# A change to a kernel

A Trainium2 kernel in Tile. Each change is traced through the code before it is run; then its result is given, and at the end why.

## The inputs

From the reference program:

~~~python
D_MODEL = 1024
BATCH = 1
SEQ = 1024
DEPTH = 1
D_MIX = D_MODEL
EPS = 1e-6
NEG = -1e30
FORCE = 1e6
F_FLOOR = 1e-30
NSA_HEADS = 8
NSA_KV_GROUPS = 2
NSA_HD = 64
CMP_LEN = 32
CMP_STRIDE = 16
CMP_HID = 256
SEL_BLOCK = 64
SEL_TOPK = 16
SEL_QBLOCK = 32
WINDOW = 512
WIN_QBLOCK = 128
HG_HEADS = 4
HG_DK = 128
HG_DV = 128
HG_CHUNK = 64
D_FF = 2752
NSA_WIDTH = NSA_HEADS * NSA_HD
HG_WIDTH = HG_HEADS * HG_DV
KV_W = NSA_KV_GROUPS * NSA_HD
IN_SIZES = (NSA_WIDTH, KV_W, KV_W, KV_W, KV_W, KV_W, KV_W, NSA_HEADS * 3,
            HG_HEADS * HG_DK, HG_HEADS * HG_DK, HG_WIDTH, HG_WIDTH)
IN_COLS = sum(IN_SIZES)
IN_SPLITS = tuple(int(v) for v in np.cumsum(IN_SIZES)[:-1])
kernel_name = "hymba_nsa_hgrn2_macaron_alibi"
_drawn_inputs = setup_inputs
def setup_inputs(seed: int = 0) -> dict:
    key = jax.random.key(seed)
    ks = jax.random.split(key, 20)
    nrm = lambda k, shape, s: jax.random.normal(k, shape, jnp.float32) * s
    gain = lambda k, shape: 1.0 + 0.02 * jax.random.normal(k, shape, jnp.float32)
    L = DEPTH
    return {
        "x": jax.random.normal(ks[0], (BATCH, SEQ, D_MODEL), jnp.float32),
        "ffn1_norm": gain(ks[1], (L, D_MODEL)),
        "ffn1_w_gu": nrm(ks[2], (L, D_MODEL, 2 * D_FF), D_MODEL ** -0.5),
        "ffn1_w_down": nrm(ks[3], (L, D_FF, D_MODEL), D_FF ** -0.5),
        "mix_norm": gain(ks[4], (L, D_MODEL)),
        "w_in": nrm(ks[5], (L, D_MODEL, IN_COLS), D_MODEL ** -0.5),
        "cmp_pos_k": nrm(ks[6], (L, CMP_LEN, NSA_HD), 0.02),
        "cmp_pos_v": nrm(ks[7], (L, CMP_LEN, NSA_HD), 0.02),
        "cmp_k_w1": nrm(ks[8], (L, CMP_LEN * NSA_HD, CMP_HID), (CMP_LEN * NSA_HD) ** -0.5),
        "cmp_k_w2": nrm(ks[9], (L, CMP_HID, NSA_HD), CMP_HID ** -0.5),
        "cmp_v_w1": nrm(ks[10], (L, CMP_LEN * NSA_HD, CMP_HID), (CMP_LEN * NSA_HD) ** -0.5),
        "cmp_v_w2": nrm(ks[11], (L, CMP_HID, NSA_HD), CMP_HID ** -0.5),
        "hgrn_lower_bound": nrm(ks[12], (L, HG_HEADS * HG_DK), 0.1),
        "hgrn_out_norm": gain(ks[13], (L, HG_DV)),
        "w_out": nrm(ks[14], (L, D_MIX, D_MODEL), D_MIX ** -0.5),
        "ffn2_norm": gain(ks[15], (L, D_MODEL)),
        "ffn2_w_gu": nrm(ks[16], (L, D_MODEL, 2 * D_FF), D_MODEL ** -0.5),
        "ffn2_w_down": nrm(ks[17], (L, D_FF, D_MODEL), D_FF ** -0.5),
        "final_norm": gain(ks[18], (D_MODEL,)),
    }
def setup_inputs(seed=0):
    import zlib
    import numpy as np
    out = dict(_drawn_inputs(seed))
    spreads = {}
    factors = {'ffn1_norm': 5.719,
     'mix_norm': 4.62,
     'cmp_pos_k': 200.0,
     'cmp_pos_v': 200.0,
     'hgrn_out_norm': 19.886,
     'ffn2_norm': 21.707,
     'final_norm': 24.589}
    for name, (base, spread) in spreads.items():
        noise = np.random.default_rng([zlib.crc32(name.encode()), seed]).standard_normal(out[name].shape)
        drawn = base * np.exp(spread * noise) if base else spread * noise
        out[name] = __import__('jax').numpy.asarray(drawn.astype(out[name].dtype))
    for name, factor in factors.items():
        out[name] = (out[name] * factor).astype(out[name].dtype)
    return out
~~~

## The kernel

This version passes the check below. Parts that the changes do not touch are left out, as marked.

~~~python
import math
from contextlib import ExitStack
import numpy as np
import concourse.bass as bass
import concourse.tile as tile
from concourse import mybir
F32 = mybir.dt.float32
F32R = mybir.dt.float32r
I32 = mybir.dt.int32
U8 = mybir.dt.uint8
BF = mybir.dt.bfloat16
AF = mybir.ActivationFunctionType
OP = mybir.AluOpType
PSUM = bass.MemoryType.PSUM
DRAM = bass.MemoryType.DRAM
S, D, FF = 1024, 1024, 2752
NT = S // 128
KT = D // 128
EPS = 1e-6
MAGIC = float(0x5F3759DF)
def gu_cols(j):
    n = min(128, FF - j * 128)
    return [(j * 128, j * 128 + n), (FF + j * 128, FF + j * 128 + n)]
GU = {j: gu_cols(j) for j in range(22)}
WIN = {"c": [(512, 768)], "v": [(896, 1024), (1152, 1304)], "k": [(768, 896), (1024, 1152)]}
# ... lines 26 to 28 left out
TILED = {"ffn1_w_gu": GU, "w_in": WIN, "ffn2_w_gu": GU}
def offsets(spec):
    at, o = {}, 0
    for k, cols in spec.items():
        n = sum(b - a for a, b in cols)
        at[k] = o, n
        o += n * D
    return at
def tiled(w, spec):
    out = []
    for cols in spec.values():
        t = np.concatenate([w[:, a:b] for a, b in cols], axis=1)
        out.append(t.reshape(KT, 128, -1).transpose(1, 0, 2).reshape(-1))
    return np.concatenate(out)
def layout(inputs):
    a = {k: np.asarray(v) for k, v in inputs.items()}
    for k, spec in TILED.items():
        a[k] = tiled(a[k][0], spec)
    a["xt"] = a["x"][0].T.copy()
    a["gt"] = np.concatenate([a[k][0].reshape(KT, 128).T for k in ("ffn1_norm", "mix_norm", "ffn2_norm")], axis=1)
    for k in ("ffn1_norm", "mix_norm", "ffn2_norm"):
        del a[k]
    return {k: np.ascontiguousarray(v) for k, v in a.items()}
class Net:
    def __init__(self, tc, ins, out):
        self.tc, self.nc, self.i, self.out = tc, tc.nc, ins, out
        self.n = 0
        self.off = {k: offsets(spec) for k, spec in TILED.items()}
    def wsrc(self, name, key):
        o, n = self.off[name][key]
        return self.i[name][o:o + n * D].rearrange("(p k c) -> p k c", p=128, k=KT)
    def nm(self, s):
        self.n += 1
        return f"{s}_{self.n}"
    def consts(self, ctx):
        tc, nc = self.tc, self.nc
        c = self.cp = ctx.enter_context(tc.tile_pool(name="const", bufs=1))
        it = c.tile([128, 128], F32, name="iota")
        nc.gpsimd.iota(it[:], pattern=[[1, 128]], base=0, channel_multiplier=-1,
                       allow_small_or_imprecise_dtypes=True)
        self.jp = it
        self.ident = c.tile([128, 128], F32, name="ident")
        nc.vector.tensor_scalar(self.ident[:], it[:], 0.0, None, op0=OP.is_equal)
    def load_gain(self, ap):
        self.gb = self.cp.tile([128, D], F32, name=self.nm("gb"), tag="gb")
        self.nc.sync.dma_start(out=self.gb[:], in_=ap.to_broadcast([128, D]))
    def load_gains_t(self):
        self.gt = self.cp.tile([128, 3 * KT], F32, name="gt")
        self.nc.scalar.dma_start(out=self.gt[:], in_=self.i["gt"])
    def banks(self, ctx, **tags):
        self.ps = ctx.enter_context(self.tc.tile_pool(name=self.nm("ps"), bufs=1, space=PSUM, reuse_waits="tile"))
        self.tags = tags
    def bank(self, tag="a"):
        return self.ps.tile([128, 512], F32, name=self.nm("b"), tag=tag, bufs=self.tags[tag])
    def split(self, hi, lo, src, hi_eng="pool", lo_eng="dve"):
        nc = self.nc
        if hi_eng == "pool":
            nc.gpsimd.tensor_scalar(out=hi, in0=src, scalar1=1.0, scalar2=1.0, op0=OP.mult, op1=OP.mult)
        else:
            nc.scalar.activation(out=hi, in_=src, func=AF.Copy)
        eng = nc.gpsimd if lo_eng == "pool" else nc.vector
        eng.tensor_tensor(out=lo, in0=src, in1=hi.bitcast(F32), op=OP.subtract)
    def mm3(self, ps, wh, wl, xh, xl, first, last):
        mm = self.nc.tensor.matmul
        mm(ps, wh, xh, start=first, stop=False)
        mm(ps, wh, xl, start=False, stop=False)
        mm(ps, wl, xh, start=False, stop=last)
    def rsqrt(self, pool, ss, n, count, tag):
        nc = self.nc
        t = pool.tile([128, 4 * n], F32, name=self.nm(tag), tag=tag, bufs=4)
        v, u, y, a = (t[:, i * n:(i + 1) * n] for i in range(4))
        nc.vector.tensor_scalar(out=v, in0=ss, scalar1=1.0 / count, scalar2=EPS, op0=OP.mult, op1=OP.add)
        nc.vector.tensor_scalar(out=y.bitcast(I32), in0=v.bitcast(I32), scalar1=-0.5, scalar2=MAGIC,
                                op0=OP.mult, op1=OP.add)
        nc.vector.tensor_scalar(out=u, in0=v, scalar1=-0.5, scalar2=None, op0=OP.mult)
        for _ in range(3):
            if n == 1:
                nc.vector.scalar_tensor_tensor(out=a, in0=y, scalar=y, in1=u, op0=OP.mult, op1=OP.mult)
            else:
                nc.vector.tensor_tensor(out=a, in0=y, in1=y, op=OP.mult)
                nc.vector.tensor_tensor(out=a, in0=a, in1=u, op=OP.mult)
            nc.vector.scalar_tensor_tensor(out=y, in0=a, scalar=1.5, in1=y, op0=OP.add, op1=OP.mult)
        return y
    def normT(self, pool, xh, xl, h, half, tag, gi, each=False):
        nc = self.nc
        ss = pool.tile([128, 4], F32, name=self.nm("ss4"), tag="ss4", bufs=2)
        xs, r = [], []
        for i in range(4):
            junk = pool.tile([128, D], BF, name=self.nm("jk"), tag="jk", bufs=1)
            nc.scalar.activation(out=junk[:], in_=h[half * 4 + i][:], func=AF.Square, accum_out=ss[:, i:i + 1])
            if each:
                r.append(self.rsqrt(pool, ss[:, i:i + 1], 1, D, "rs"))
        if not each:
            y = self.rsqrt(pool, ss[:], 4, D, "rs4")
            r = [y[:, i:i + 1] for i in range(4)]
        for i in range(4):
            xn = pool.tile([128, D], F32, name=self.nm("xn"), tag="xn", bufs=4)
            nc.vector.tensor_scalar(xn[:], h[half * 4 + i][:], r[i], None, op0=OP.mult)
            xs.append(xn)
        for kt in range(KT):
            b = self.bank(tag)
            for i in range(4):
                nc.tensor.transpose(b[:, i * 128:(i + 1) * 128], xs[i][:, kt * 128:(kt + 1) * 128], self.ident[:])
            g = self.gt[:, gi * KT + kt:gi * KT + kt + 1]
            hi = xh[kt // 2][half][:, kt % 2, :]
            nc.scalar.activation(out=hi, in_=b[:], func=AF.Copy, scale=g)
            nc.vector.scalar_tensor_tensor(out=xl[kt // 2][half][:, kt % 2, :], in0=b[:], scalar=g,
                                           in1=hi.bitcast(F32), op0=OP.mult, op1=OP.subtract)
    def normR(self, pool, h, half, ones, R, hr):
        nc = self.nc
        ss = pool.tile([128, 4], F32, name=self.nm("ss4"), tag="ss4", bufs=2)
        for i in range(4):
            junk = pool.tile([128, D], BF, name=self.nm("jk"), tag="jk", bufs=1)
            nc.scalar.activation(out=junk[:], in_=h[half * 4 + i][:], func=AF.Square, accum_out=ss[:, i:i + 1])
        y = self.rsqrt(pool, ss[:], 4, D, "rs4")
        b = self.bank("b")
        for i in range(4):
            dg = pool.tile([128, 128], F32, name=self.nm("dg"), tag="dg", bufs=2)
            nc.vector.tensor_scalar(dg[:], self.ident[:], y[:, i:i + 1], None, op0=OP.mult)
            nc.tensor.matmul(b[:, i * 128:(i + 1) * 128], ones, dg[:], start=True, stop=True)
        nc.scalar.activation(out=R[:, half * 512:half * 512 + 512], in_=b[:], func=AF.Copy)
        nc.vector.tensor_scalar(hr[:, half * 4:half * 4 + 4], y, 0.5, None, op0=OP.mult)
    def splitT(self, raw, X, kt, half, gi):
        nc = self.nc
        kp, e = kt // 2, kt % 2
        nc.sync.dma_start(out=raw[:, e, :], in_=self.i["xt"][kt * 128:kt * 128 + 128, half * 512:half * 512 + 512])
        g = self.gt[:, gi * KT + kt:gi * KT + kt + 1]
        hi = X[0][kp][half][:, e, :]
        nc.scalar.activation(out=hi, in_=raw[:, e, :], func=AF.Copy, scale=g)
        nc.vector.scalar_tensor_tensor(out=X[1][kp][half][:, e, :], in0=raw[:, e, :], scalar=g,
                                       in1=hi.bitcast(F32), op0=OP.mult, op1=OP.subtract)
    def warm(self, p):
        nc = self.nc
        z = p.tile([128, D], BF, name="z", tag="jk", bufs=1)
        nc.vector.memset(z[:, :520], 0.0)
        nc.scalar.activation(out=z[:, 514:515], in_=z[:, 512:513], func=AF.Copy)
        b = self.bank("b")
        for _ in range(9):
            nc.tensor.matmul(b[:], z[:, 128:256], z[:, :512], start=True, stop=True)
    def xt_tiles(self, pool, halves=(0, 1), kps=range(4)):
        t = [[[None, None] for _ in range(4)] for _ in range(2)]
        for half in halves:
            for kp in kps:
                for hl in range(2):
                    t[hl][kp][half] = pool.tile([128, 2, 512], F32R, name=self.nm("xT"), tag="xT", bufs=16)
        return t
    def wtile(self, pool, name, key, todo=None):
        nc, W = self.nc, self.WW
        src = self.wsrc(name, key)
        n = src.shape[2]
        h = pool.tile([128, KT, W], F32R, name=self.nm("wh"), tag="wh", bufs=2)
        l = pool.tile([128, KT, W], F32R, name=self.nm("wl"), tag="wl", bufs=2)
        raw = [pool.tile([128, 4, W], F32, name=self.nm("wr"), tag="wr", bufs=2) for _ in range(2)]
        def part(k0, m, *how):
            k = slice(k0, k0 + m)
            r = raw[k0 // 4][:, k0 % 4:k0 % 4 + m, :n]
            nc.sync.dma_start(out=r, in_=src[:, k])
            self.split(h[:, k, :n], l[:, k, :n], r, *how)
        if todo is None:
            for kh in range(2):
                part(kh * 4, 4)
        else:
            todo += [part]
        return [[t[:, kt, :n] for kt in range(KT)] for t in (h, l)]
    def wpages(self, c):
        h, l = [], []
        for kp in range(4):
            raw = self.ap.tile([128, 2, 256], F32, name=self.nm("wr"), tag="kr", bufs=4)
            self.nc.sync.dma_start(out=raw[:], in_=c[kp * 256:(kp + 1) * 256, :].rearrange("(k p) c -> p k c", p=128))
            th, tl = (self.qp.tile([128, 2, 256], F32R, name=self.nm("wq"), tag="qa", bufs=16) for _ in range(2))
            self.split(th[:], tl[:], raw[:])
            h += [th[:, 0, :], th[:, 1, :]]
            l += [tl[:, 0, :], tl[:, 1, :]]
        return h, l
    def gemm_fm(self, ps, w, c0, n, x, half):
        for kt in range(KT):
            self.mm3(ps, w[0][kt][:, c0:c0 + n], w[1][kt][:, c0:c0 + n],
                     x[0][kt // 2][half][:, kt % 2, :], x[1][kt // 2][half][:, kt % 2, :],
                     kt == 0, kt == KT - 1)
    def gemm_fm2(self, ps0, ps1, w, x, half):
        for kt in range(KT):
            for i, ps in enumerate((ps0, ps1)):
                c = slice(i * 128, i * 128 + 128)
                self.mm3(ps, w[0][kt][:, c], w[1][kt][:, c],
                         x[0][kt // 2][half][:, kt % 2, :], x[1][kt // 2][half][:, kt % 2, :],
                         kt == 0, kt == KT - 1)
    def ffn(self, pool, wp, h, x, name, first, order=range(NT), norm=None, njt=22, chunk=2):
        nc = self.nc
        w_down = self.i[name + "_w_down"][0]
        halves = (order[0] // 4, 1 - order[0] // 4)
        for j0 in range(0, njt, chunk):
            js = list(range(j0, min(j0 + chunk, njt)))
            HT = {}
            DW = {}
            w = dict(first) if j0 == 0 else {}
            for half, j in [(half, j) for half in halves for j in js] if j0 == 0 else \
                    [(half, j) for j in js for half in halves]:
                n = min(128, FF - j * 128)
                if j not in w:
                    w[j] = self.wtile(wp, name + "_w_gu", j)
                if 1:
                    g = self.bank()
                    if n == 128:
                        u = self.bank()
                        if norm and j == 0:
                            self.gemm_fm2(g[:], u[:], w[j], x, half)
                        else:
                            self.gemm_fm(g[:], w[j], 0, 128, x, half)
                            self.gemm_fm(u[:], w[j], 128, 128, x, half)
                        u = u[:]
                    else:
                        self.gemm_fm(g[:], w[j], 0, 128, x, half)
                        u = g[64:128, :]
                    sg = pool.tile([128, 512], F32, name=self.nm("sg"), tag="sg", bufs=2)
                    gs = g[:n]
                    if norm:
                        gs = sg[:n]
                        nc.vector.tensor_tensor(out=gs, in0=g[:n], in1=norm[0][:n, half * 512:half * 512 + 512], op=OP.mult)
                    nc.scalar.activation(out=sg[:n], in_=gs, func=AF.Silu)
                    nc.vector.tensor_tensor(out=sg[:n], in0=u, in1=sg[:n], op=OP.mult)
                    hh = pool.tile([128, 512], F32R, name=self.nm("hh"), tag="ht", bufs=8)
                    hl = n == 128 and pool.tile([128, 512], F32R, name=self.nm("hl"), tag="ht", bufs=8)
                    if n == 128:
                        self.split(hh[:], hl[:], sg[:], "act")
                    else:
                        nc.scalar.activation(out=hh[:64], in_=sg[:64], func=AF.Copy)
                        nc.vector.tensor_tensor(out=hh[64:], in0=sg[:64], in1=hh[:64].bitcast(F32), op=OP.subtract)
                    HT[j, half] = hh, hl
            for ch in range(2):
                for j in js:
                    n = min(128, FF - j * 128)
                    raw = pool.tile([128, 512], F32, name=self.nm("dr"), tag="dr", bufs=3)
                    for e in range(0, 128, n):
                        nc.sync.dma_start(out=raw[e:e + n], in_=w_down[j * 128:j * 128 + n, ch * 512:(ch + 1) * 512])
                    dh = pool.tile([128, 512], F32R, name=self.nm("dh"), tag="dw", bufs=8)
                    dl = pool.tile([128, 512], F32R, name=self.nm("dl"), tag="dw", bufs=8)
                    self.split(dh[:], dl[:], raw[:])
                    DW[j, ch] = dh, dl
            for tt in order:
                for ch in range(2):
                    b = self.bank("b")
                    c0 = (tt % 4) * 128
                    for j in js:
                        n = min(128, FF - j * 128)
                        hh, hl = HT[j, tt // 4]
                        dh, dl = DW[j, ch]
                        mm = nc.tensor.matmul
                        if hl:
                            mm(b[:], hl[:, c0:c0 + 128], dh[:], start=(j == js[0]), stop=False)
                        mm(b[:], hh[:, c0:c0 + 128], dh[:], start=not hl and j == js[0], stop=False)
                        mm(b[:], hh[:n, c0:c0 + 128], dl[:n], start=False, stop=(j == js[-1]))
                    hv = h[tt][:, ch * 512:(ch + 1) * 512]
                    nc.vector.scalar_tensor_tensor(out=hv, in0=b[:], scalar=norm[1][:, tt:tt + 1] if norm else 0.5, in1=hv, op0=OP.mult, op1=OP.add)
    def gemm_tm(self, ps, w, n, x, tt):
        half, c0 = tt // 4, (tt % 4) * 128
        for kt in range(KT):
            xh = x[0][kt // 2][half][:, kt % 2, c0:c0 + 128]
            xl = x[1][kt // 2][half][:, kt % 2, c0:c0 + 128]
            wh, wl = w[0][kt][:, :n], w[1][kt][:, :n]
            mm = self.nc.tensor.matmul
            mm(ps, xh, wh, start=kt == 0, stop=False)
            mm(ps, xh, wl, start=False, stop=False)
            mm(ps, xl, wh, start=False, stop=kt == KT - 1)
    def mixer_consts(self, tp):
        nc, c = self.nc, self.cp
        tmp = tp.tile([128, 4, 128], F32, name="ctmp", tag="sg", bufs=2)
        ti, tj, xf, up = (tmp[:, i, :] for i in range(4))
        ti, tj = ti.bitcast(I32), tj.bitcast(I32)
        nc.gpsimd.iota(ti, pattern=[[0, 128]], base=0, channel_multiplier=1)
        nc.gpsimd.iota(tj, pattern=[[1, 128]], base=0, channel_multiplier=0)
        nc.vector.tensor_tensor(out=ti, in0=ti, in1=tj, op=OP.bitwise_xor)
        nc.vector.tensor_copy(out=xf, in_=ti)
        nc.vector.tensor_scalar(up, self.jp[:], 0.0, None, op0=OP.is_gt)
        nc.vector.tensor_tensor(out=xf, in0=xf, in1=up, op=OP.mult)
        self.lev = []
        for l in range(5):
            m = 1 << l
            nc.vector.tensor_scalar(up, xf, float(m), None, op0=OP.is_ge)
            k = c.tile([128, 128], U8, name=f"lev{l}")
            nc.vector.scalar_tensor_tensor(out=k[:], in0=xf, scalar=float(2 * m), in1=up,
                                           op0=OP.is_lt, op1=OP.mult)
            self.lev.append(k)
        lb = c.tile([128, 4], F32, name="lb")
        nc.sync.dma_start(out=lb[:], in_=self.i["hgrn_lower_bound"].rearrange("o (h d) -> d (o h)", d=128))
        e = c.tile([128, 4], F32, name="lbe")
        r = c.tile([128, 4], F32, name="lbr")
        nc.vector.tensor_tensor(out=e[:], in0=lb[:], in1=lb[:], op=OP.subtract)
        nc.scalar.activation(out=e[:], in_=e[:], func=AF.Exp)
        nc.vector.reciprocal(out=r[:], in_=e[:])
        nc.vector.tensor_tensor(out=e[:], in0=e[:], in1=r[:], op=OP.mult)
        self.lb = c.tile([128, 4], F32, name="lbv")
        self.lb1 = c.tile([128, 4], F32, name="lb1")
        nc.vector.tensor_tensor(out=self.lb[:], in0=e[:], in1=e[:], op=OP.subtract)
        nc.vector.tensor_scalar(self.lb1[:], self.lb[:], -1.0, 1.0, op0=OP.mult, op1=OP.add)
        self.onorm = c.tile([128, 1], F32, name="onorm")
        nc.sync.dma_start(out=self.onorm[:], in_=self.i["hgrn_out_norm"].rearrange("o d -> d o"))
    def hgrn_proj(self, p, wp, x, hh):
        nc = self.nc
        w = self.wtile(wp, "w_in", ("qf", hh))
        u = [{}, {}]
        for half in range(2):
            t = u[half]
            b = self.bank()
            self.gemm_fm(b[:], w, 0, 128, x, half)
            q = t["q"] = p.tile([128, 512], F32, name=self.nm("q"), tag="qfk", bufs=12)
            nc.scalar.activation(out=q[:], in_=b[:], func=AF.Sigmoid)
            nc.vector.tensor_tensor(out=q[:], in0=b[:], in1=q[:], op=OP.mult)
            b = self.bank()
            self.gemm_fm(b[:], w, 128, 128, x, half)
            f = t["f"] = p.tile([128, 512], F32, name=self.nm("f"), tag="qfk", bufs=12)
            k = t["k"] = p.tile([128, 512], F32, name=self.nm("k"), tag="qfk", bufs=12)
            nc.scalar.activation(out=f[:], in_=b[:], func=AF.Sigmoid)
            nc.scalar.activation(out=k[:], in_=b[:], func=AF.Sigmoid, scale=-1.0)
            nc.vector.tensor_scalar(f[:], f[:], self.lb1[:, hh:hh + 1], self.lb[:, hh:hh + 1], op0=OP.mult, op1=OP.add)
            nc.vector.tensor_scalar(f[:], f[:], 1e-30, None, op0=OP.max)
            nc.vector.tensor_scalar(k[:], k[:], self.lb1[:, hh:hh + 1], None, op0=OP.mult)
        w = self.wtile(wp, "w_in", ("vg", hh))
        for half in range(2):
            t = u[half]
            v = t["v"] = p.tile([128, 4, 128], F32, name=self.nm("v"), tag="vg", bufs=8)
            g = t["g"] = p.tile([128, 4, 128], F32, name=self.nm("g"), tag="vg", bufs=8)
            for c in range(4):
                b = self.bank()
                self.gemm_tm(b[:, :256], w, 256, x, half * 4 + c)
                nc.scalar.activation(out=g[:, c, :], in_=b[:, 128:256], func=AF.Sigmoid)
                nc.vector.tensor_tensor(out=g[:, c, :], in0=b[:, 128:256], in1=g[:, c, :], op=OP.mult)
                nc.scalar.activation(out=v[:, c, :], in_=b[:, 0:128], func=AF.Copy)
        return u
    def hgrn_unit(self, p, t, half, state, mo):
# ... lines 358 to 360 left out
        A = p.tile([128, 4, 128], F32, name=self.nm("A"), tag="A", bufs=2)
        ft = p.tile([128, 512], F32, name=self.nm("ft"), tag="ft", bufs=2)
        def score(m=128):
            b = self.bank("b")
            for c in range(4):
                if m < 32 or m == 128:
                    s = slice(c * 128, c * 128 + 128)
                    mm(b[:, s], k[:, s], q[:, s], start=True, stop=True)
                else:
                    for o in range(0, 128, 2 * m):
                        s = slice(c * 128 + o, c * 128 + o + m)
                        t = slice(c * 128 + o + m, c * 128 + o + 2 * m)
                        mm(b[o:o + m, t], k[:, s], q[:, t], start=True, stop=True)
            return b[:].rearrange("p (c t) -> p c t", c=4)
        bc = lambda m: m[:, None, :].to_broadcast([128, 4, 128])
        b = score()
        nc.vector.tensor_tensor(out=q[:], in0=q[:], in1=f[:], op=OP.mult)
        nc.vector.tensor_tensor(out=A[:], in0=b, in1=bc(self.ident), op=OP.mult)
        F, o = f[:], 0
        for l in range(7):
# ... lines 381 to 389 left out
            if m < 32:
                nc.vector.copy_predicated(out=A[:], mask=bc(self.lev[l]), data=b)
            else:
                for i in range(0, 128, 2 * m):
                    sl = slice(i, i + m), slice(None), slice(i + m, i + 2 * m)
                    nc.scalar.activation(out=A[sl], in_=b[sl], func=AF.Copy)
            F = ft[:, o:o + n]
            o += n
        b = self.bank("b")
        for c in range(4):
            s = slice(c * 128, c * 128 + 128)
            nc.tensor.transpose(b[:, s], k[:, s], self.ident[:])
        KTt = p.tile([128, 4, 128], F32, name=self.nm("KT"), tag="KT", bufs=2)
        nc.scalar.activation(out=KTt[:], in_=b[:].rearrange("p (c t) -> p c t", c=4), func=AF.Copy)
        nst = 4 if half == 0 else 3
        ub = self.bank("b")
        for c in range(nst):
            mm(ub[:, c * 128:c * 128 + 128], KTt[:, c, :], v[:, c, :], start=True, stop=True)
        sts = [state]
        for c in range(nst):
            ns = p.tile([128, 128], F32, name=self.nm("st"), tag="st", bufs=8)
            us = ub[:, c * 128:c * 128 + 128]
            if sts[-1] is None:
                nc.vector.tensor_copy(out=ns[:], in_=us)
            else:
                nc.vector.scalar_tensor_tensor(out=ns[:], in0=sts[-1][:], scalar=F[:, c:c + 1], in1=us,
                                               op0=OP.mult, op1=OP.add)
            sts.append(ns)
        ob = self.bank("b")
        for c in range(4):
            s = slice(c * 128, c * 128 + 128)
            mm(ob[:, s], A[:, c, :], v[:, c, :], start=True, stop=sts[c] is None)
            if sts[c] is not None:
                mm(ob[:, s], q[:, s], sts[c][:], start=False, stop=True)
        o4 = f[:].rearrange("p (c t) -> p c t", c=4)
        ss = p.tile([128, 4], F32, name=self.nm("ss"), tag="hss", bufs=2)
        for c in range(4):
            nc.scalar.activation(out=o4[:, c, :], in_=ob[:, c * 128:c * 128 + 128], func=AF.Square,
                                 accum_out=ss[:, c:c + 1])
        r = self.rsqrt(p, ss[:], 4, 128, "hr")
        for c in range(4):
            nc.vector.scalar_tensor_tensor(out=o4[:, c, :], in0=ob[:, c * 128:c * 128 + 128], scalar=r[:, c:c + 1],
                                           in1=g[:, c, :], op0=OP.mult, op1=OP.mult)
        b = self.bank("b")
        for c in range(4):
            nc.tensor.transpose(b[:, c * 128:c * 128 + 128], o4[:, c, :], self.ident[:])
        nc.scalar.activation(out=mo[:], in_=b[:], func=AF.Copy, scale=self.onorm[:, 0:1])
        return sts[-1]
    def compress(self, p, sp, w, x):
# ... lines 439 to 441 left out
        for s in range(2):
            r = p.tile([128, 1024], F32, name=self.nm("cr"), tag="cr", bufs=2)
            for half in range(2):
                b = self.bank()
                self.gemm_fm(b[:], w, s * 128, 128, x, half)
                nc.scalar.activation(out=r[:, half * 512:half * 512 + 512], in_=b[:], func=AF.Copy)
            raw.append(r)
        pos = p.tile([32, 128], F32, name="pos")
        nc.sync.dma_start(out=pos[0:16, :], in_=self.i["cmp_pos_k"][0].rearrange("(i l) d -> i (l d)", l=2))
        nc.sync.dma_start(out=pos[16:32, :], in_=self.i["cmp_pos_v"][0].rearrange("(i l) d -> i (l d)", l=2))
        b = self.bank("b")
        nc.tensor.transpose(b[:, :32], pos[:], self.ident[:32, :32])
        posT = p.tile([128, 32], F32, name="posT")
        nc.vector.tensor_copy(out=posT[:], in_=b[:, :32])
        self.kch = sp.tile([128, 2, 64], F32R, name="kch")
        self.kcl = sp.tile([128, 64], F32R, name="kcl")
        self.vcm = sp.tile([64, 2, 64], F32, name="vcm")
        nc.vector.tensor_scalar(self.kch[:, :, 63], self.ident[:, 0:2], 0.0, None, op0=OP.mult)
        nc.vector.tensor_scalar(self.kcl[:, 63:64], self.ident[:, 0:1], 0.0, None, op0=OP.mult)
        for s in range(2):
            w1 = self.i["cmp_v_w1" if s else "cmp_k_w1"][0].rearrange("(i p) c -> p i c", p=128)
            w2 = self.i["cmp_v_w2" if s else "cmp_k_w2"][0].rearrange("(m p) c -> p m c", p=128)
            w2t = p.tile([128, 2, 64], F32, name=self.nm("w2"), tag="w2", bufs=2)
            nc.sync.dma_start(out=w2t[:], in_=w2)
            fl = p.tile([128, 16, 2, 63], F32, name=self.nm("fl"), tag="fl", bufs=1)
# ... lines 467 to 476 left out
            for i in range(0, 16, 2):
                w1t = p.tile([128, 2, 256], F32, name=self.nm("w1"), tag="w1", bufs=4)
# ... lines 479 to 483 left out
            hid = p.tile([128, 2, 126], F32, name=self.nm("hid"), tag="hid", bufs=2)
            for m in range(2):
                nc.scalar.activation(out=hid[:, m, :], in_=hb[m][:, :126], func=AF.Gelu_apprx_tanh)
            if s == 0:
# ... lines 488 to 490 left out
                for g in range(2):
# ... lines 492 to 494 left out
                    nc.vector.tensor_tensor(out=self.kcl[g * 64:g * 64 + 64, :63], in0=src,
                                            in1=self.kch[0:64, g, :63].bitcast(F32), op=OP.subtract)
            else:
                b = self.bank("b")
                for g in range(2):
                    for m in range(2):
# ... lines 501 to 504 left out
    def att_proj_kv(self, p, wp, x):
        nc = self.nc
        w = self.wtile(wp, "w_in", "v")
        self.vraw = p.tile([128, 8, 256], F32, name="vraw")
        self.gate = p.tile([128, 8, 24], F32, name="gate")
        for tt in range(8):
            b = self.bank()
            self.gemm_tm(b[:, :280], w, 280, x, tt)
            nc.scalar.activation(out=self.vraw[:, tt, :], in_=b[:, :256], func=AF.Copy)
            nc.scalar.activation(out=self.gate[:, tt, :], in_=b[:, 256:280], func=AF.Sigmoid)
        w = self.wtile(wp, "w_in", "k")
        self.kraw = [[None, None], [None, None]]
        for s in range(2):
            for half in range(2):
                b = self.bank()
                self.gemm_fm(b[:], w, s * 128, 128, x, half)
                r = p.tile([128, 512], F32, name=self.nm("kr"), tag="kr", bufs=4)
                nc.scalar.activation(out=r[:], in_=b[:], func=AF.Copy)
                self.kraw[s][half] = r
    def att_proj_q(self, p, wp, x):
        nc = self.nc
        self.QA = {}
        for g in range(2):
            w = self.wtile(wp, "w_in", ("q", g))
            for half in range(2):
                for m in range(2):
                    b = self.bank()
                    self.gemm_fm(b[:], w, m * 128, 128, x, half)
                    for e in range(2):
                        h = g * 4 + m * 2 + e
                        sc = 2.0 ** (h - 2)
                        t = p.tile([128, 512], F32R, name=self.nm("qa"), tag="qa", bufs=16)
                        hi = t[g * 64:g * 64 + 64, :]
                        lo = t[64 - g * 64:128 - g * 64, :]
                        src = b[e * 64:e * 64 + 64, :]
                        nc.scalar.activation(out=hi, in_=src, func=AF.Copy, scale=sc)
                        nc.vector.scalar_tensor_tensor(out=lo, in0=src, scalar=sc, in1=hi.bitcast(F32),
                                                       op0=OP.mult, op1=OP.subtract)
                        self.QA[h, half] = t
    def att_tables(self, p):
        nc = self.nc
        d = self.cp.tile([128, 1024], F32, name="dsel", tag="gb")
# ... lines 547 to 551 left out
        d = p.tile([128, 640], F32, name="dwin")
# ... lines 553 to 559 left out
        d = p.tile([128, 120], F32, name="dcmp")
# ... lines 561 to 568 left out
    def att_kv(self, p):
        nc = self.nc
        self.KA = {}
        self.KL = {}
        self.evac = 0
        for s in range(2):
            for half in range(2):
                self.KL[s, half] = p.tile([128, 512], F32R, name=self.nm("kl"), tag="kl", bufs=4)
        for g in range(2):
            pb = slice(g * 64, g * 64 + 64)
            for half in range(2):
                for s in range(2):
                    r = self.kraw[s][half][pb, :]
                    ka = self.KA[s, g, half] = p.tile([128, 512], F32R, name=self.nm("ka"), tag="ka", bufs=8)
                    nc.scalar.activation(out=ka[pb, :], in_=r, func=AF.Copy)
                    nc.vector.tensor_copy(out=ka[64 - g * 64:128 - g * 64, :], in_=r)
                    nc.vector.tensor_tensor(out=self.KL[s, half][pb, :], in0=r, in1=ka[pb, :].bitcast(F32),
                                            op=OP.subtract)
    def att_soft(self, p, g, qb, hh):
        nc = self.nc
        mm = nc.tensor.matmul
        h = g * 4 + hh
        slope = 2.0 ** -(h + 1)
        qa = self.QA[h, qb // 4]
        qc = slice((qb % 4) * 128, (qb % 4) * 128 + 128)
        rows = slice(g * 64, g * 64 + 64)
        P1 = self.xp.tile([128, 1024], F32, name=self.nm("P"), tag="xT", bufs=16)
        P2 = p.tile([128, 704], F32, name=self.nm("P2"), tag="P2", bufs=8)
        st = p.tile([128, 12], F32, name=self.nm("sm"), tag="sm", bufs=8)
        lo = max(0, qb - 4)
        def seg(ka, kl, w, dst, tab, mi):
            b = self.bank()
            mm(b[:, :w], qa[:, qc], ka, start=True, stop=False)
            mm(b[:, :w], qa[rows, qc], kl, start=False, stop=True)
            br, j = mi
            out = st[:, br:br + 1] if j == 0 else st[:, 9 + br:10 + br]
            nc.vector.tensor_tensor_reduce(out=dst, in0=b[:, :w], in1=tab, op0=OP.add, op1=OP.max, scale=slope,
                                           scalar=-3.0e38 if j == 0 else st[:, br:br + 1], accum_out=out)
            return out
        mx = []
        for br, s in ((1, 0), (2, 1)):
            k0 = 0 if s == 0 else lo
            j = 0
            for half in range(2):
# ... lines 613 to 617 left out
                if s == 0:
                    dst, tab = P1[:, a * 128:e * 128], self.dsel[:, 896 + (a - qb) * 128:896 + (e - qb) * 128]
                else:
                    dst = P2[:, (a - lo) * 128:(e - lo) * 128]
                    tab = self.dwin[:, 512 + (a - qb) * 128:512 + (e - qb) * 128]
                m = seg(self.KA[s, g, half][:, kc], self.KL[s, half][rows, kc], w, dst, tab, (br, j))
                j += 1
            mx.append((br, m))
        m = seg(self.kch[:, g, :], self.kcl[rows, :], 64, P2[:, 640:704], self.dcmp[:, 56 - 8 * qb:120 - 8 * qb], (0, 0))
        mx.append((0, m))
        for br, m in mx:
            nc.vector.tensor_scalar(st[:, 3 + br:4 + br], m, -1.0, None, op0=OP.mult)
# ... lines 630 to 638 left out
    def att_pv(self, p, g, qb, Ps, M):
# ... lines 640 to 646 left out
        O = self.bank("o")
        parts = 0
        for n, (i, c, w, v) in enumerate(blocks):
            if n * 4 >= parts * len(blocks):
                parts += 1
                yield
            b = self.bank("b")
            for hh in range(4):
                nc.tensor.transpose(b[:w, hh * 128:hh * 128 + 128], Ps[hh][i][:, c:c + w], self.ident[:])
            t = p.tile([128, 512], F32, name=self.nm("pt"), tag="pt", bufs=5)
            self.evac += 1
            if self.evac % 5 < 3:
                nc.scalar.activation(out=t[:w], in_=b[:w], func=AF.Copy)
            else:
                nc.vector.tensor_copy(out=t[:w], in_=b[:w])
            pb = slice(n % 2 * 64, n % 2 * 64 + 64)
            mm(O[pb], v, t[:w], start=n < 2, stop=n >= len(blocks) - 2, tile_position=(0, n % 2 * 64))
        tmp = p.tile([64, 4, 128], F32, name=self.nm("ot"), tag="ot", bufs=2)
        nc.scalar.activation(out=tmp[:], in_=O[64:128].rearrange("p (h q) -> p h q", h=4), func=AF.Copy)
        nc.vector.tensor_tensor(out=tmp[:], in0=O[0:64].rearrange("p (h q) -> p h q", h=4), in1=tmp[:], op=OP.add)
        qc = slice((qb % 4) * 128, (qb % 4) * 128 + 128)
        half = qb // 4
        for e in range(2):
            o = [M[hl][g][half][e * 64:e * 64 + 64, :, qc] for hl in range(2)]
            t = tmp[:, e::2, :]
            nc.gpsimd.tensor_scalar(out=o[0], in0=t, scalar1=1.0, scalar2=1.0, op0=OP.mult, op1=OP.mult)
            nc.vector.tensor_tensor(out=o[1], in0=t, in1=o[0].bitcast(F32), op=OP.subtract)
def body(ctx, tc, ins, out):
    nc = tc.nc
    net = Net(tc, ins, out)
    net.consts(ctx)
    net.WW = 280
    x = ins["x"][0]
    hspill = ctx.enter_context(tc.tile_pool(name="spill", bufs=1, space=DRAM)).tile([S, D], F32, name="hspill")
    pool = lambda c, name, side=None: c.enter_context(tc.tile_pool(name=name, bufs=1, side=side, reuse_waits="tile"))
    def banks(c=[None], **tags):
        if c[0] is not None:
            c[0].close()
        c[0] = ExitStack()
        net.banks(c[0], **tags)
        return c[0]
    banks(a=4, b=4)
    xp = net.xp = pool(ctx, "xp")
    cw = ExitStack()
    wp = pool(cw, "wp1")
    with ExitStack() as cf:
        hp = pool(cf, "h1", "right")
        np_ = pool(cf, "n1", "right")
        pp = pool(cf, "f1", "right")
        h = [hp.tile([128, D], F32, name=f"h{tt}") for tt in range(NT)]
        ld = lambda tt: nc.sync.dma_start(out=h[tt][:], in_=x[tt * 128:(tt + 1) * 128, :])
        X = net.xt_tiles(xp)
        net.load_gains_t()
        net.warm(np_)
        R = net.cp.tile([128, D], F32, name="R", tag="gb")
        hr = net.cp.tile([128, NT], F32, name="hr")
        ones = np_.tile([128, 128], F32, name="ones")
        nc.gpsimd.memset(ones[:], 1.0)
        raws = lambda: [np_.tile([128, 2, 512], F32, name=net.nm("xn"), tag="xn", bufs=4) for _ in range(4)]
        raw, todo = raws(), []
        w = {0: net.wtile(wp, "ffn1_w_gu", 0, todo)}
        for kt in range(KT):
            net.splitT(raw[kt // 2], X, kt, 0, 0)
            if kt % 2 == 0:
                todo[0](kt, 2, "act")
        w[1] = net.wtile(wp, "ffn1_w_gu", 1)
        for tt in range(4):
            ld(tt)
        net.normR(np_, h, 0, ones[:], R, hr)
        raw = raws()
        for kt in range(KT):
            net.splitT(raw[kt // 2], X, kt, 1, 0)
        for tt in range(4, NT):
            ld(tt)
        net.normR(np_, h, 1, ones[:], R, hr)
        net.ffn(pp, wp, h, X, "ffn1", w, norm=(R, hr))
        net.mixer_consts(pp)
        wc = net.wtile(wp, "w_in", "c")
        X = net.xt_tiles(xp)
        for half in range(2):
            net.normT(np_, X[0], X[1], h, half, "ab"[half], 1)
        for tt in range(NT):
            nc.sync.dma_start(out=hspill[tt * 128:(tt + 1) * 128, :], in_=h[tt][:])
    mohg = {}
    with ExitStack() as cm:
        mop = pool(cm, "mo", "right")
        sp = pool(cm, "small", "right")
        ap_ = net.ap = pool(cm, "att", "right")
        with cw:
            with ExitStack() as cc:
                net.compress(pool(cc, "cmp", "right"), sp, wc, X)
            with ExitStack() as ch:
                hg = pool(ch, "hg", "right")
                for hh in range(4):
                    u = net.hgrn_proj(hg, wp, X, hh)
                    st = None
                    for half in range(2):
                        mohg[hh, half] = mop.tile([128, 512], F32, name=f"mohg{hh}{half}")
                        st = net.hgrn_unit(hg, u[half], half, st, mohg[hh, half])
                net.att_proj_kv(ap_, wp, X)
            qp = net.qp = pool(cm, "q", "right")
            net.att_proj_q(qp, wp, X)
            kp = pool(cm, "k", "right")
            net.att_kv(kp)
        banks(a=4, b=3, o=1)
        M = [[[None, None] for _ in range(4)] for _ in range(2)]
        def m_tiles(kp, half):
            t = net.xt_tiles(xp, (half,), (kp,))
            for hl in range(2):
                M[hl][kp][half] = t[hl][kp][half]
        with ExitStack() as ca:
            sp2 = pool(ca, "soft")
            net.att_tables(sp2)
            pv = None
            for g in range(2):
                for qb in (0, 7, 1, 6, 2, 5, 4, 3):
                    Ps = []
                    for hh in range(4):
                        Ps.append(net.att_soft(sp2, g, qb, hh))
                        if pv:
                            next(pv, None)
# ... lines 768 to 777 left out
        for half in (1, 0):
            for kp in range(2):
                m_tiles(2 + kp, half)
                for e in range(2):
                    net.split(M[0][2 + kp][half][:, e, :], M[1][2 + kp][half][:, e, :], mohg[2 * kp + e, half][:],
                              ("act", "pool")[e])
        hp = pool(ctx, "h2")
        order = (4, 5, 6, 7, 0, 1, 2, 3)
        h = [None] * NT
        for tt in order:
            h[tt] = hp.tile([128, D], F32, name=f"g{tt}")
            nc.sync.dma_start(out=h[tt][:], in_=hspill[tt * 128:(tt + 1) * 128, :])
        for cq in range(4):
            for tt in order:
                b = net.bank()
                net.gemm_tm(b[:, :256], w, 256, M, tt)
                hv = h[tt][:, cq * 256:cq * 256 + 256]
                nc.vector.tensor_tensor(out=hv, in0=b[:, :256], in1=hv, op=OP.add)
                if tt == order[0] and cq < 3:
                    w2 = net.wpages(wo[cq + 1])
            w = w2
    np_ = pool(ctx, "n2", "right")
    X = net.xt_tiles(xp, (1, 0))
    net.normT(np_, X[0], X[1], h, 1, "b", 2)
    pp = pool(ctx, "f2", "right")
    wp = pool(ctx, "wp3")
    net.WW = 256
    w0 = net.wtile(wp, "ffn2_w_gu", 0)
    net.normT(np_, X[0], X[1], h, 0, "b", 2)
    net.ffn(pp, wp, h, X, "ffn2", {0: w0}, order)
    net.load_gain(ins["final_norm"][None, :])
    for tt in order:
        ss = pp.tile([128, 2], F32, name=net.nm("ss"), tag="ss", bufs=4)
        y = np_.tile([128, D], F32, name=net.nm("y"), tag="xn", bufs=4)
        for ch in range(2):
            c = slice(ch * 512, ch * 512 + 512)
            junk = np_.tile([128, 512], BF, name=net.nm("jk"), tag="jk", bufs=1)
            nc.scalar.activation(out=junk[:], in_=h[tt][:, c], func=AF.Square, accum_out=ss[:, ch:ch + 1])
            nc.gpsimd.tensor_tensor(out=y[:, c], in0=h[tt][:, c], in1=net.gb[:, c], op=OP.mult)
        nc.vector.tensor_tensor(out=ss[:, 0:1], in0=ss[:, 0:1], in1=ss[:, 1:2], op=OP.add)
        r = net.rsqrt(pp, ss[:, 0:1], 1, D, "rs")
        for ch in range(2):
            c = slice(ch * 512, ch * 512 + 512)
            nc.scalar.activation(out=y[:, c], in_=y[:, c], func=AF.Copy, scale=r)
            nc.sync.dma_start(out=out[0, tt * 128:(tt + 1) * 128, c], in_=y[:, c])
    banks.__defaults__[0][0].close()
def kernel(**inputs):
# ... lines 825 to 828 left out
    for name, a in layout(inputs).items():
        arrays[f"in_{name}_dram"] = a
        ins[name] = nc.dram_tensor(f"in_{name}_dram", a.shape, mybir.dt.from_np(a.dtype), kind="ExternalInput").ap()
    out = nc.dram_tensor("out_0_dram", (1, S, D), F32, kind="ExternalOutput").ap()
# ... lines 833 to 838 left out
~~~

## The check

Each version is built for the chip and then run in the instruction-level simulator with its race detector on. The run must end, and the outputs must be finite and agree with the reference within bounds. A version can fail by a data race, a semaphore race, a deadlock, NaN or inf, wrong values, a read of memory that it has not written, or a refusal by the build. The simulator fills memory that was never written with NaN and refuses most reads of bytes that still belong to an earlier tile. Tile gives a tile its slot at its first write; tiles of one tag take their slots in the order in which the code first writes them, while other ready work may be reordered; a deadlock over slots is found when the kernel is built.

## Change 1, to the kernel above

~~~diff
--- before.py
+++ after.py
@@ -221,39 +221,46 @@
             HT = {}
             DW = {}
             w = dict(first) if j0 == 0 else {}
-            for half, j in [(half, j) for half in halves for j in js] if j0 == 0 else \
-                    [(half, j) for j in js for half in halves]:
+            def evac(j, half, g, u):
                 n = min(128, FF - j * 128)
-                if j not in w:
-                    w[j] = self.wtile(wp, name + "_w_gu", j)
-                if 1:
-                    g = self.bank()
-                    if n == 128:
-                        u = self.bank()
+                sg = pool.tile([128, 512], F32, name=self.nm("sg"), tag="sg", bufs=2)
+                if norm:
+                    nc.vector.tensor_tensor(out=sg[:n], in0=g, in1=norm[0][:n, half * 512:half * 512 + 512], op=OP.mult)
+                    g = sg[:n]
+                nc.scalar.activation(out=sg[:n], in_=g, func=AF.Silu)
+                nc.vector.tensor_tensor(out=sg[:n], in0=u, in1=sg[:n], op=OP.mult)
+                hh = pool.tile([128, 512], F32R, name=self.nm("hh"), tag="ht", bufs=8)
+                hl = n == 128 and pool.tile([128, 512], F32R, name=self.nm("hl"), tag="ht", bufs=8)
+                if n == 128:
+                    self.split(hh[:], hl[:], sg[:], "act")
+                else:
+                    nc.scalar.activation(out=hh[:64], in_=sg[:64], func=AF.Copy)
+                    nc.vector.tensor_tensor(out=hh[64:], in0=sg[:64], in1=hh[:64].bitcast(F32), op=OP.subtract)
+                HT[j, half] = hh, hl
+            for jh in [[(j, half) for j in js] for half in halves] if j0 == 0 else \
+                    [[(j, half)] for j in js for half in halves]:
+                later = []
+                for j, half in jh:
+                    if j not in w:
+                        w[j] = self.wtile(wp, name + "_w_gu", j)
+                    tag = "b" if norm and j0 == 0 and half == halves[1] else "a"
+                    g = self.bank(tag)
+                    if FF - j * 128 < 128:
+                        self.gemm_fm(g[:], w[j], 0, 128, x, half)
+                        g, u = g[:64], g[64:]
+                    else:
+                        u = self.bank(tag)
                         if norm and j == 0:
                             self.gemm_fm2(g[:], u[:], w[j], x, half)
                         else:
                             self.gemm_fm(g[:], w[j], 0, 128, x, half)
                             self.gemm_fm(u[:], w[j], 128, 128, x, half)
-                        u = u[:]
-                    else:
-                        self.gemm_fm(g[:], w[j], 0, 128, x, half)
-                        u = g[64:128, :]
-                    sg = pool.tile([128, 512], F32, name=self.nm("sg"), tag="sg", bufs=2)
-                    gs = g[:n]
-                    if norm:
-                        gs = sg[:n]
-                        nc.vector.tensor_tensor(out=gs, in0=g[:n], in1=norm[0][:n, half * 512:half * 512 + 512], op=OP.mult)
-                    nc.scalar.activation(out=sg[:n], in_=gs, func=AF.Silu)
-                    nc.vector.tensor_tensor(out=sg[:n], in0=u, in1=sg[:n], op=OP.mult)
-                    hh = pool.tile([128, 512], F32R, name=self.nm("hh"), tag="ht", bufs=8)
-                    hl = n == 128 and pool.tile([128, 512], F32R, name=self.nm("hl"), tag="ht", bufs=8)
-                    if n == 128:
-                        self.split(hh[:], hl[:], sg[:], "act")
-                    else:
-                        nc.scalar.activation(out=hh[:64], in_=sg[:64], func=AF.Copy)
-                        nc.vector.tensor_tensor(out=hh[64:], in0=sg[:64], in1=hh[:64].bitcast(F32), op=OP.subtract)
-                    HT[j, half] = hh, hl
+                        g, u = g[:], u[:]
+                    later.append((j, half, g, u))
+                if norm and j0 == 0:
+                    norm[2](half)
+                for a in later:
+                    evac(*a)
             for ch in range(2):
                 for j in js:
                     n = min(128, FF - j * 128)
@@ -712,14 +719,12 @@
         w[1] = net.wtile(wp, "ffn1_w_gu", 1)
         for tt in range(4):
             ld(tt)
-        net.normR(np_, h, 0, ones[:], R, hr)
         raw = raws()
         for kt in range(KT):
             net.splitT(raw[kt // 2], X, kt, 1, 0)
         for tt in range(4, NT):
             ld(tt)
-        net.normR(np_, h, 1, ones[:], R, hr)
-        net.ffn(pp, wp, h, X, "ffn1", w, norm=(R, hr))
+        net.ffn(pp, wp, h, X, "ffn1", w, norm=(R, hr, lambda half: net.normR(np_, h, half, ones[:], R, hr)))
         net.mixer_consts(pp)
         wc = net.wtile(wp, "w_in", "c")
         X = net.xt_tiles(xp)
~~~

### Trace

1. The diff, hunk by hunk.
 - `ffn`, new `evac(j, half, g, u)`: the old evacuation (multiply by `norm[0]`, Silu, product with `u`, split into `hh`/`hl`) becomes a function. It touches tag `sg` (2 slots), tag `ht` (8 slots) and the two PSUM views passed in.
 - `ffn`, loop: the trips are grouped into lists `jh`. In chunk 0 there is one list per half, holding every `j`; in later chunks each list holds one pair.
 - `ffn`, banks: `tag = "b" if norm and j0 == 0 and half == halves[1] else "a"`; `g` and `u` take that tag.
 - `ffn`, after a list's GEMMs: `norm[2](half)` in chunk 0 when `norm` is set, then `evac` for every entry of `later`.
 - `body`: both direct `net.normR` calls are removed; `norm` gains a third member, a lambda calling `net.normR(np_, h, half, ones[:], R, hr)`.

2. Does the grouping keep every (j, half) pair? Chunk 0 has `js = [0, 1]` and `halves = (0, 1)`, because `order[0]` is 0. The lists are [(0,0),(1,0)] and [(0,1),(1,1)], the old order. The middle chunk `j0 = 10` gives [(10,0)], [(10,1)], [(11,0)], [(11,1)], the old order again. The last chunk `j0 = 20` has `js = [20, 21]`; for `j = 21`, `FF - 2688 = 64`, below 128, so one bank is taken and `g[:64]`, `g[64:]` are passed. The old code used `g[:64]` and `g[64:128, :]`. Same partitions, same operands. `HT` receives all four keys in each chunk.

3. Does `evac` alter the arithmetic? `n` is computed inside it from its own `j`. For `n == 128`, `g` and `u` are full `g[:]`, `u[:]`, matching `sg[:n]`. With `norm`, `g` is rebound to `sg[:n]` before Silu reads it. `norm[0]` is still `R`, and the later `norm[1][:, tt:tt + 1]` is still `hr`. For ffn2, `norm` is None: the tag is "a", `norm[2]` is never indexed, and `evac` reads `g` straight from PSUM. No value changes.

4. Who writes `R` and `hr` before they are read? For half 0, `norm[2](0)` writes `R[:, 0:512]` and `hr[:, 0:4]`, and `evac` of (0,0) then reads `R[:, 0:512]`. For half 1, `norm[2](1)` writes `R[:, 512:1024]` and `hr[:, 4:8]` before `evac` of (0,1) in code order. The down projection reads `hr` after both. In chunks 1 and later both halves are already there. `h[0..7]` is loaded before `ffn` and first modified by chunk 0's down projection, after both `normR` calls. The bytes have writers in time, provided each writer can run.

5. Slots of tag "a" in chunk 0, half 0. `banks(a=4, b=4)` makes 8 one-bank tiles, all of PSUM's 8 banks. (0,0) takes a0 for `g` and a1 for `u`; (1,0) takes a2 and a3. `normR(0)` asks `self.bank("b")`. Before it, tag "b" has had only `warm`'s tile, which nothing reads after its 9 matmuls. So b has a free slot, the four `dg` matmuls run, the activation copies the bank into `R[:, :512]`, and both evacuations proceed. This half closes: 4 of 4 a-slots are held, while the factor comes through b.

6. Slots of tag "b" in chunk 0, half 1. Here `half == halves[1]`, so the tag is "b". The requests in code order are:
 - (0,1): `g` takes slot 1 of 4, `u` takes slot 2;
 - (1,1): `g` takes slot 3, `u` takes slot 4;
 - `norm[2](1)`: `b = self.bank("b")` inside `normR`, a fifth tile.
 Tiles of one tag are first written in code order, so the four GEMM tiles are written before `normR`'s tile. The `warm` tile and `normR(0)`'s tile can be released first and their slots reused, but that only makes room for the four GEMM tiles.

7. Can any of those four be released before the fifth is written? Their readers are in `evac`: `g` is read by `nc.vector.tensor_tensor(out=sg[:n], in0=g, in1=norm[0][:n, half * 512:half * 512 + 512], op=OP.mult)`, and `u` by the product after the Silu of that result. With `half = 1` the multiply reads `R[:, 512:1024]`. Its writer is `nc.scalar.activation(out=R[:, half * 512:half * 512 + 512], in_=b[:], func=AF.Copy)` in `normR(1)`, which reads the fifth tile. That tile's first writer is `nc.tensor.matmul(b[:, i * 128:(i + 1) * 128], ones, dg[:], start=True, stop=True)`, and it needs a slot. `u` is no way out either: the Silu must follow the multiply.

8. The cycle in full: the `dg` matmul waits for a "b" slot; every slot is held by `g` or `u` of half 1; each is released only after its `evac`; each `evac` waits for `R[:, 512:1024]`; that comes only from the `dg` matmul. Could the "a" banks help? The `normR` request names "b", and the tags do not share slots. Could reordering help? The multiply truly depends on `R`, and the order of first writes within tag "b" is fixed. The loop's last "b" users before the down projection are these five, so no later instruction frees a slot.

9. Remaining resources. Tag `wh` and tag `wl` have 2 slots each, holding j = 0 and 1, both loaded before `ffn`; chunk 0 loads no third. Tag `ht` has 8: chunk 0 needs 2 halves by 2 j by 2 tiles, exactly 8, as before. Tag `sg` has 2, turning over once per `evac`. Tag `xn` has 4: the second `raws()` reuses slots whose readers are the half 0 `splitT` operations, independent of `normR`. `ss4` has 2 and `rs4` has 4, for two calls. The `ones` tile comes from GpSimd memset before use. Operand kinds are unchanged, so no engine rule is touched: the Trainium skill allows VectorE and ScalarE reads of PSUM, and each vector multiply has one PSUM input.

10. Weighing. Values, writers and the other tags hold. Half 0 passes because its accumulators lie in "a". Half 1 of chunk 0 in ffn1 puts four live accumulators in a tag of four, and then asks the same tag for the bank on which their release depends. That needs no particular schedule, and it is met while slots are assigned, before any run. The forecast is a deadlock over the "b" slots, found when the kernel is built.

Verdict before the run: it deadlocks (chance of passing: 3 in 100).

### Result

The version deadlocked.

~~~text
DeadlockException: Deadlock detected!
Tile dsel_8371 (needed by I-8372, InstIota from kernel.py::554) is waiting for a slot of tag 'gb' of pool 'const' (bufs=1); all of that tag's slots are held by R_122.
Tile dg_69_498 (needed by I-499, InstTensorScalarPtr from kernel.py::147) is waiting for a slot of tag 'dg' of pool 'n1' (bufs=2); all of that tag's slots are held by dg_67_492, dg_68_495.
Tile dr_142_944 (needed by I-945, InstDMACopy from kernel.py::269) is waiting for a slot of tag 'dr' of pool 'f1' (bufs=3); all of that tag's slots are held by dr_133_926, dr_136_932, dr_139_938.
Tile dh_134_928 (needed by I-930, InstTensorScalarPtr from kernel.py::86) is waiting for a slot of tag 'dw' of pool 'f1' (bufs=8); all of that tag's slots are held by dh_78_524, dh_81_530, dh_84_536, dh_87_542, dl_79_525, dl_82_531, dl_85_537, dl_88_543.
Tile b_66_491 (needed by I-494, InstMatmult from kernel.py::148) is waiting for a slot of tag 'b' of pool 'ps_1' (bufs=4); all of that tag's slots are held by b_56_369, b_57_370, b_58_419, b_59_420.
Tile b_123_810 (needed by I-812, InstMatmult from kernel.py::93) is waiting for a slot of tag 'a' of pool 'ps_1' (bufs=4); all of that tag's slots are held by b_109_684, b_110_685, b_114_742, b_115_743.
Tile wr_219_1484 (needed by I-1486, InstDMACopy from kernel.py::185) is waiting for a slot of tag 'wr' of pool 'wp1' (bufs=2); all of that tag's slots are held by wr_177_1206, wr_178_1207.
Tile wh_175_1204 (needed by I-1209, InstTensorScalarPtr from kernel.py::86) is waiting for a slot of tag 'wh' of pool 'wp1' (bufs=2); all of that tag's slots are held by wh_119_800, wh_161_1078.
If the tiles on a line above must be live at the same time, raise bufs= for their tag or give some of them another tag.
  line 838, in kernel: with tile.TileContext(nc) as tc:
~~~

## Trying a fix

Steps 6 to 8 found this fault. In the message, b_66_491, wanted by the matmul of line 148, is the fifth tile, and b_56_369, b_57_370, b_58_419 and b_59_420 are half 1's four accumulators. `normR` must take the tag that its half's accumulators leave free.

~~~diff
--- before.py
+++ after.py
@@ -142,5 +142,5 @@
             nc.scalar.activation(out=junk[:], in_=h[half * 4 + i][:], func=AF.Square, accum_out=ss[:, i:i + 1])
         y = self.rsqrt(pool, ss[:], 4, D, "rs4")
-        b = self.bank("b")
+        b = self.bank("ba"[half])
         for i in range(4):
             dg = pool.tile([128, 128], F32, name=self.nm("dg"), tag="dg", bufs=2)
~~~

Half 0 keeps its factor in "b" while its accumulators fill "a". Half 1's factor becomes the fifth "a" tile; it waits only for an evacuation of half 0, whose `R[:, :512]` is already supplied through "b". Chunk 1's "a" tiles and the down projection's "b" tiles come later. The eight banks stay eight. The remaining risk is a second cycle hidden behind this one, over `dg` or `sg`, but their two slots each turn over without half 1's accumulators. Chance of passing: 90 in 100.

The patched version passed the check.

The run confirms that `self.bank("ba"[half])` removes the cycle and that no second fault lay behind it; the patched version was not run on a chip. The patch cures the fault for the check and keeps the deferred evacuations. It gives up some freedom: half 1's factor now waits for a slot in "a" that an evacuation of half 0 frees. "`normR` must take the tag" is too strong: calling `normR` for half 1 before that half's GEMMs would also break the cycle.

## Why change 1 failed

The deciding rule comes from the build's slot assignment: within a tag, first writes keep code order, so a later tile cannot pass earlier ones whose release depends on it. Before the change, both `normR` calls stood ahead of `ffn`, so each factor's bank was requested before any accumulator that needed it. The patch again gives each factor a slot whose release does not depend on that factor.

On a chip. The build stops while the instructions are being ordered, so no program exists and nothing reaches a chip.

The trace in hindsight. The forecast was right, and steps 6 to 8 decided it; they hold. Step 9 did not list every remaining tag: among others it passed over `dg`, whose four tiles per `normR` call use two slots. The message shows it full, as a consequence of the blocked matmuls, and in the patched version two slots suffice. Step 5's view that half 0 gets through fits the message, where none of the four "b" holders belongs to half 0, and the patched version relies on it: half 0's evacuations free the "a" slot that half 1's factor takes.

To carry over. When accumulators are held until a helper delivers a factor, count the live tiles of the tag the helper draws from, for each half separately. If the held tiles are first written ahead of the helper's own tile, fill the tag, and their release needs that tile, the build finds a cycle.
